# A change to a kernel

A Trainium2 kernel in Tile. Each change is traced through the code before it is run; then its result is given, and at the end why.

## The inputs

From the reference program:

~~~python
D_MODEL = 2048
BATCH = 1
SEQ = 256
DEPTH = 2
MEM_LEN = 256
N_HEADS = 12
MIX_WIDTH = 3 * D_MODEL // 4
HEAD_DIM = MIX_WIDTH // N_HEADS
DIFF_QK_DIM = HEAD_DIM // 2
N_KV_HEADS = 4
GQA_GROUP = N_HEADS // N_KV_HEADS
KV_WIDTH = N_KV_HEADS * HEAD_DIM
WINDOW = 128
BLOCK = 128
N_MEM_HEADS = 4
MEM_WIDTH = D_MODEL - MIX_WIDTH
MEM_HEAD_DIM = MEM_WIDTH // N_MEM_HEADS
D_FF = 4 * D_MODEL
N_BUCKETS = 32
MAX_DISTANCE = 128
RMS_EPS = 1e-6
NEG_INF = -1e30
N_LAYERS_A = (DEPTH + 1) // 2
N_LAYERS_B = DEPTH // 2
IN_A = 3 * MIX_WIDTH + MEM_WIDTH
IN_B = MIX_WIDTH + 2 * KV_WIDTH + MEM_WIDTH
kernel_name = "hybrid_diffattn_swa_sink_memxattn_encoder"
_drawn_inputs = setup_inputs
def setup_inputs(seed: int = 0) -> dict:
    key = jax.random.key(seed)
    ks = jax.random.split(key, 26)
    f32 = jnp.float32
    def w(k, shape, fan_in):
        return jax.random.normal(k, shape, f32) * fan_in ** -0.5
    def gain(k, shape):
        return 1.0 + 0.05 * jax.random.normal(k, shape, f32)
    x = jax.random.normal(ks[0], (BATCH, SEQ, D_MODEL), f32)
    mem = jax.random.normal(ks[1], (BATCH, MEM_LEN, D_MODEL), f32)
    offset = jax.random.randint(ks[2], (BATCH, 1), 0, 1024, dtype=jnp.int32)
    positions = offset + jnp.arange(SEQ, dtype=jnp.int32)[None, :]
    return {
        "x": x,
        "mem": mem,
        "positions": positions,
        "rel_bias": 0.5 * jax.random.normal(ks[3], (N_BUCKETS, N_HEADS), f32),
        "norm_attn": gain(ks[4], (DEPTH, D_MODEL)),
        "norm_mem": gain(ks[5], (DEPTH, D_MODEL)),
        "norm_mlp": gain(ks[6], (DEPTH, D_MODEL)),
        "w_in_a": w(ks[7], (N_LAYERS_A, D_MODEL, IN_A), D_MODEL),
        "a_q_norm": gain(ks[8], (N_LAYERS_A, DIFF_QK_DIM)),
        "a_k_norm": gain(ks[9], (N_LAYERS_A, DIFF_QK_DIM)),
        "a_lambda_q1": 0.1 * jax.random.normal(ks[10], (N_LAYERS_A, DIFF_QK_DIM), f32),
        "a_lambda_k1": 0.1 * jax.random.normal(ks[11], (N_LAYERS_A, DIFF_QK_DIM), f32),
        "a_lambda_q2": 0.1 * jax.random.normal(ks[12], (N_LAYERS_A, DIFF_QK_DIM), f32),
        "a_lambda_k2": 0.1 * jax.random.normal(ks[13], (N_LAYERS_A, DIFF_QK_DIM), f32),
        "a_subln": gain(ks[14], (N_LAYERS_A, HEAD_DIM)),
        "w_in_b": w(ks[15], (N_LAYERS_B, D_MODEL, IN_B), D_MODEL),
        "b_q_norm": gain(ks[16], (N_LAYERS_B, HEAD_DIM)),
        "b_k_norm": gain(ks[17], (N_LAYERS_B, HEAD_DIM)),
        "b_sink": 0.5 * jax.random.normal(ks[18], (N_LAYERS_B, N_HEADS), f32),
        "w_mem_kv": w(ks[19], (DEPTH, D_MODEL, 2 * MEM_WIDTH), D_MODEL),
        "m_q_norm": gain(ks[20], (DEPTH, MEM_HEAD_DIM)),
        "m_k_norm": gain(ks[21], (DEPTH, MEM_HEAD_DIM)),
        "w_out": w(ks[22], (DEPTH, MIX_WIDTH + MEM_WIDTH, D_MODEL), MIX_WIDTH + MEM_WIDTH),
        "w_up": w(ks[23], (DEPTH, D_MODEL, D_FF), D_MODEL),
        "w_down": w(ks[24], (DEPTH, D_FF, D_MODEL), D_FF),
    }
def setup_inputs(seed=0):
    import zlib
    import numpy as np
    out = dict(_drawn_inputs(seed))
    spreads = {}
    factors = {'norm_mem': 8.0,
     'a_lambda_q1': 8.0,
     'b_q_norm': 8.0,
     'b_k_norm': 8.0,
     'b_sink': 8.0,
     'm_q_norm': 8.0,
     'm_k_norm': 8.0,
     'a_lambda_q2': 3.134}
    for name, (base, spread) in spreads.items():
        noise = np.random.default_rng([zlib.crc32(name.encode()), seed]).standard_normal(out[name].shape)
        drawn = base * np.exp(spread * noise) if base else spread * noise
        out[name] = __import__('jax').numpy.asarray(drawn.astype(out[name].dtype))
    for name, factor in factors.items():
        out[name] = (out[name] * factor).astype(out[name].dtype)
    return out
~~~

## The kernel

This version passes the check below. Parts that the changes do not touch are left out, as marked.

~~~python
import math
from collections import deque
from contextlib import ExitStack
import numpy as np
import concourse.bacc as bacc
import concourse.bass as bass
import concourse.tile as tile
from concourse import mybir
from concourse._compat import with_exitstack
from concourse.bass_utils import run_bass_kernel_spmd
from concourse.masks import make_identity
F32 = mybir.dt.float32
# ... lines 13 to 17 left out
AX = mybir.AxisListType
P = 128
S = 256
D = 2048
KT = D // P
FF = 4 * D
EPS = 1e-6
NEG = -1e30
LOWEST = -3.0e38
GAP = 3
# ... lines 28 to 33 stand in the diff
ROWS_AT = 6
PREP_AT = 9
BGAP = 4
SCORED = 4
RES_AT = 8
RES_GAP = 1
SQ_WAIT = 3
# ... lines 41 to 52 stand in the diff
LAM_INIT = 0.8 - 0.6 * math.exp(-0.3 * 0)
G_ATTN, G_MEM, G_MLP = 0, 2 * KT, 4 * KT
G_AQ, G_AK, G_BQ, G_BK = 96, 97, 98, 99
G_MQ, G_MK, G_SUB = 100, 102, 104
NG = 105
R_SINK = 256
R_POS = 268
NR = 524
@with_exitstack
def trunk(ctx: ExitStack, tc: tile.TileContext, xin, xtok, memin, memtok, posrel, gcol, rows,
          w_a, w_b, w_mem, w_out, w_up, w_down, out):
    nc = tc.nc
    cp = ctx.enter_context(tc.tile_pool(name="cp", bufs=1))
    wp = ctx.enter_context(tc.tile_pool(name="wp", bufs=4))
    xp = ctx.enter_context(tc.tile_pool(name="xp", bufs=1))
    tp = ctx.enter_context(tc.tile_pool(name="tp", bufs=1))
    pp = ctx.enter_context(tc.tile_pool(name="pp", bufs=4, space=bass.MemoryType.PSUM))
    dp = ctx.enter_context(tc.tile_pool(name="dp", bufs=1, space=bass.MemoryType.DRAM))
    uid = [0]
    def nm(s):
        uid[0] += 1
        return f"{s}{uid[0]}"
    def bank(tag="aux"):
        return pp.tile([P, 512], F32, tag=tag, name=nm(tag))
    def quad(tag, shape=(P, 2, 2, 256), dt=F32R):
        return xp.tile(list(shape), dt, tag=tag, name=nm(tag), bufs={"x2": 8, "h2": 6, "blk": 10}[tag])
    class Halves:
        def __init__(self, tag_of=lambda pair: "x2"):
            self.tag_of = tag_of
            self.pairs = {}
        def __getitem__(self, k):
            return self.pairs[k // 2][:, k % 2]
        def new(self, k):
            if k // 2 not in self.pairs:
                self.pairs[k // 2] = quad(self.tag_of(k // 2))
            return self[k]
    def blk(shape, dt):
        return quad("blk", shape, dt)
    def big(shape):
        return xp.tile(shape, F32, tag="big", name=nm("big"), bufs=1)
    def t2k(shape, dt=F32):
        return tp.tile(shape, dt, tag="t2k", name=nm("t2k"), bufs=6)
    def t1k():
        return tp.tile([P, 256], F32, tag="t1k", name=nm("t1k"), bufs=4)
    def small(n):
        return tp.tile([P, n], F32, tag="sm", name=nm("sm"), bufs=36)
    def as32(t):
        return t.bitcast(F32)
    gc = cp.tile([P, NG], F32, name="gc")
    nc.scalar.dma_start(gc[:, 0:KT], gcol[:, 0:KT])
    xt = cp.tile([P, 2, D], F32, name="xt")
    nc.scalar.preload_act_table_set("natural_log_exp_and_others")
    ident = cp.tile([P, P], F32, name="ident")
    make_identity(nc, ident)
    ones = cp.tile([P, P], F32, name="ones")
    nc.vector.memset(ones, 1.0)
    warm = bank()
    for _ in range(WARM):
# ... lines 111 to 116 left out
    def inv_sqrt(dst, src, n):
        y = small(n)
        nc.scalar.activation(y, src, AF.Ln)
        nc.scalar.activation(y, y, AF.Exp, scale=-0.5)
        e = small(n)
        nc.vector.tensor_tensor(e, y, y, op=ALU.mult)
        nc.vector.scalar_tensor_tensor(e, e, -0.5, src, op0=ALU.mult, op1=ALU.mult)
        nc.vector.scalar_tensor_tensor(dst, e, 1.5, y, op0=ALU.add, op1=ALU.mult)
# ... lines 125 to 127 left out
    class Stage:
        def __init__(self, f, gap, after=None, light=False):
            self.f = f
            self.gap = gap
# ... lines 132 to 139 left out
    def Light(f, gap):
        return Stage(f, gap, gap, True)
    class Task:
        def __init__(self, stages, after=(), wait=0, gap=GAP, front=False):
            self.stages = deque(stages)
            self.after = list(after)
            self.gap = gap
            self.ready = clock[0] + wait
            tasks.insert(0 if front else len(tasks), self)
        def can(self):
            return all(not t.stages for t in self.after)
        def light(self):
            return getattr(self.stages[0], "light", False)
        def room(self):
            return getattr(self.stages[0], "room", lambda: True)()
        def step(self):
            done = self.stages.popleft()
            done()
            gap = getattr(done, "after", None)
            if gap is None:
                gap = getattr(self.stages[0], "gap", None) if self.stages else None
                gap = self.gap if gap is None else gap
            self.ready = clock[0] + gap
            if not self.stages:
                tasks.remove(self)
    def tick(n=1):
        clock[0] += 1
        for t in [t for t in tasks if t.light()]:
            if t.ready <= clock[0] and t.can():
                t.step()
        for _ in range(n):
            for t in tasks:
                if t.ready <= clock[0] and t.can() and t.room():
                    t.step()
                    break
    def flush(only=None):
        def left():
            return tasks if only is None else [t for t in only if t.stages]
        while left():
            t = left()[0]
            while not t.can():
                t = next(a for a in t.after if a.stages)
            t.step()
    weights = {"a": w_a, "b": w_b, "mem0": w_mem[0], "mem1": w_mem[1], "out0": w_out[0], "out1": w_out[1],
               "up0": w_up[0], "up1": w_up[1], "down0": w_down[0], "down1": w_down[1]}
    plan = deque()
    def plan_chunks(name, chunks):
        plan.extend((name, c, j) for c in chunks for j in range(8))
# ... lines 188 to 203 stand in the diff
    done = [None]
    sums = {}
    slots = deque()
    def raw_quad(name, shape, taken=None):
        if name.startswith("out"):
            return quad("blk", shape, F32)
        taken.append(slots.popleft())
# ... lines 211 to 216 stand in the diff
    def first_sum(a, first, upper):
        nc.vector.tensor_tensor(a, first.rearrange("p (a n) -> p a n", a=2), upper.unsqueeze(1).broadcast_to([P, 2, 512]), op=ALU.add)
    def make_sums(layer):
        name = f"down{layer}"
        def copy(h, j):
            made_in[name, h, j] = dp.tile([P, 2, 512], F32, name=nm("madesum"))
            after_piece(nc.gpsimd.dma_start(made_in[name, h, j].rearrange("p a n -> p (a n)"), weights[name][h, 2 * j]))
        def add(h, j):
            upper = weights[name][h, 2 * j + 1][:, 512:1024]
            nc.gpsimd.dma_start(made_in[name, h, j], upper.unsqueeze(1).broadcast_to([P, 2, 512]), accum_op=ALU.add)
        def after_piece(ins):
            tc.add_manual_dep(ins.ins, done[0].ins.name, mybir.DependencyInfo(mybir.DependencyClass.Sync, mybir.DependencyReason.DATA),
                              reason="behind a piece")
        def step(i):
            if i:
                add(*wanted[i - 1])
            if i < len(wanted):
                copy(*wanted[i])
        wanted = [(h, j) for h in range(2) for j in fast_pairs(name, h)]
        at = fetched[0] + SUM_AT[layer]
        for i in range(len(wanted) + 1):
            making.append((at, lambda i=i: step(i)))
            at += SUM_GAP if at < before_up[layer] else SUM_GAP_UP
    making = deque()
    fetched = [0]
    before_up = [i for i, (name, c, j) in enumerate(plan) if name.startswith("up") and (c, j) == (0, 0)]
    made_in = {}
    hidden_in, hids = {}, {}
    loaded = {}
    def load_pair(name, c, p, early=False):
        key = (name, c, p)
        if key in loaded or p not in fast_pairs(name, c) or early and len(slots) < 4:
            return
        src = weights[name][c]
        taken = []
        first = raw_quad(name, (P, 1024), taken)
        nc.sync.dma_start(first, src[2 * p])
        if key in made_in:
            a = raw_quad(name, (P, 2, 512), taken)
            nc.sync.dma_start(a, made_in[key])
            raw = t2k([P, 512])
            nc.sync.dma_start(raw, src[2 * p + 1][:, 0:512])
        else:
            a = None
            raw = raw_quad(name, (P, 1024), taken)
            nc.sync.dma_start(raw, src[2 * p + 1])
        loaded[key] = first, raw, a, taken
    def sum_pair(name, c, p):
        key = (name, c, p)
        first, raw, a, taken = loaded.pop(key)
# ... lines 267 to 270 left out
        nc.vector.tensor_tensor(b[:, 0, :], a[:, 1, :], first[:, 0:512], op=ALU.add)
        nc.vector.tensor_tensor(b[:, 1, :], b[:, 0, :], raw[:, 0:512], op=ALU.add)
        ah, al, bh, bl = [quad(sums_tag(key), (P, 2, 512)) for _ in range(4)]
        split(ah, al, a)
        split(bh, bl, b)
        sums[key] = (ah, al, bh, bl)
        slots.extend(taken)
    def load_hidden(k):
        if k in hidden_in and k not in hids:
            hids[k] = t2k([P, 512])
            nc.sync.dma_start(hids[k], hidden_in[k])
    def fetch(parts=1, lead=None):
        name, c, j = plan.popleft()
        src = weights[name][c, j]
        p = j // 2
        seven_ = p in fast_pairs(name, c)
        down = name.startswith("down")
        if seven_:
            load_pair(name, c, p)
# ... lines 290 to 300 stand in the diff
        if seven_:
            with tc.issue_after(done[0].ins):
                if j % 2 == 1:
                    split(hi[:, 0:512], lo[:, 0:512], raw[:, 0:512])
                    sum_pair(name, c, p)
                else:
                    split(hi, lo, raw)
        else:
            for i in range(parts):
                s = slice(i * n, (i + 1) * n)
                if lead is not None:
                    lead(i)
                behind[0] = nc.sync.dma_start(raw[:, s], src[:, s])
                done[0] = split(hi[:, s], lo[:, s], raw[:, s])
        ready.append(((name, c, j), hi, lo))
    def piece(name, c, j, lead=None):
        if lead is not None:
            fetch(2, lead)
            if j == 7:
                for _ in range(AHEAD):
                    fetch()
        else:
            while plan and len(ready) <= AHEAD:
                fetch()
        key, hi, lo = ready.popleft()
        assert key == (name, c, j), (key, name, c, j)
        fetched[0] += 1
        while making and making[0][0] <= fetched[0]:
            making.popleft()[1]()
        return hi, lo
    def split_gain(hi, lo, src, g):
        nc.scalar.activation(hi, src, AF.Copy, scale=g)
        nc.vector.scalar_tensor_tensor(lo, src, g, as32(hi), op0=ALU.mult, op1=ALU.subtract)
    def split(hi, lo, src):
        nc.scalar.copy(hi, src)
        return nc.vector.tensor_tensor(lo, src, as32(hi), op=ALU.subtract)
    def make_x2(X2, k, src, g):
        t = X2.new(k)
        split_gain(t[:, 0, :], t[:, 1, :], src, g)
    def chunk_sq(c):
        for t in range(2):
            junk = t2k([P, 512])
            nc.scalar.activation(junk, xt[:, t, c * 512:(c + 1) * 512], AF.Square, accum_out=ssq[:, t, c:c + 1])
    def mean_sq():
        e1 = small(2)
        nc.vector.tensor_reduce(e1, ssq, axis=AX.X, op=ALU.add)
        nc.vector.tensor_scalar(e1, e1, 1.0 / D, EPS, op0=ALU.mult, op1=ALU.add)
# ... lines 348 to 354 left out
    def to_features(c, X2, gain, tag):
        def two(i):
            pt = bank(tag)
            for dd in range(2):
                d = 4 * c + 2 * i + dd
                for t in range(2):
                    nc.tensor.transpose(out=pt[:, dd * S + t * P:dd * S + (t + 1) * P], in_=xt[:, t, d * P:(d + 1) * P], identity=ident)
            for dd in range(2):
                d = 4 * c + 2 * i + dd
                make_x2(X2, d, pt[:, dd * S:(dd + 1) * S], gc[:, gain + d:gain + d + 1])
        return Task([lambda: two(0), lambda: two(1)], wait=1, gap=1)
    def chunk_tok(w, c, X2, before=None, lead=None, steps=1):
        ps = [bank("mm") for _ in range(2)]
        for j in range(8):
            if before is not None:
                before(j)
            hi, lo = piece(w, c, j, lead and (lambda i: lead(2 * j + i)))
            for kk in range(2):
                for t in range(2):
                    k = 2 * j + kk
                    ws = slice(kk * 512, kk * 512 + 512)
                    xh = X2[k][:, 0, t * P:(t + 1) * P]
                    xl = X2[k][:, 1, t * P:(t + 1) * P]
                    nc.tensor.matmul(ps[t], lhsT=xh, rhs=hi[:, ws], start=(k == 0), stop=False)
                    nc.tensor.matmul(ps[t], lhsT=xh, rhs=lo[:, ws], start=False, stop=False)
                    nc.tensor.matmul(ps[t], lhsT=xl, rhs=hi[:, ws], start=False, stop=(k == KT - 1))
            tick(steps)
        return ps
    def chunk_out(w, c, nj, x2_of, tag, steps=1):
        ps = [bank(tag) for _ in range(4)]
        def cols(kk, o):
            return slice(kk * 512 + o * P, kk * 512 + (o + 1) * P)
        def hi_mm(o, k, hi, x2):
            nc.tensor.matmul(ps[o], lhsT=hi[:, cols(k % 2, o)], rhs=x2.rearrange("p a s -> p (a s)"),
                             start=(k == 0), stop=(k == 2 * nj - 1))
        def lo_mm(o, k, lo, x2):
            nc.tensor.matmul(ps[o][:, 256:512], lhsT=lo[:, cols(k % 2, o)], rhs=x2[:, 0, :], start=False, stop=False)
        for j in range(0, nj, 2):
            two = [piece(w, c, j + i) for i in range(2)]
            x2 = [x2_of(2 * j + i) for i in range(4)]
            if j == 0:
                for o in range(4):
                    hi_mm(o, 0, two[0][0], x2[0])
            for kk in range(4):
                for o in range(4):
                    lo_mm(o, 2 * j + kk, two[kk // 2][1], x2[kk])
            for kk in range(1 if j == 0 else 0, 4):
                for o in range(4):
                    hi_mm(o, 2 * j + kk, two[kk // 2][0], x2[kk])
            for _ in range(2):
                tick(steps)
        return ps
# ... lines 407 to 411 left out
    def one_of_eight(own, n, t, k, k_last, two, at):
        three(own[n][t], k == 0, k == k_last, lambda part: at(k % 2, t, part), two[(k + n) % 2], UPPER if n else LOWER)
    def differences(t2, h):
        v = t2k([P, 512])
        h4 = h.rearrange("p (a s) -> p a s", a=4)
        nc.vector.tensor_tensor(v[:, 0:256].rearrange("p (a s) -> p a s", a=2), h4[:, 0:4:3, :],
                                h4[:, 1:2, :].broadcast_to([P, 2, P]), op=ALU.subtract)
        nc.vector.tensor_tensor(v[:, 256:384], h[:, 384:512], v[:, 0:128], op=ALU.add)
        nc.vector.tensor_tensor(v[:, 384:512], h[:, 256:384], v[:, 256:384], op=ALU.subtract)
        split(t2[:, 0, :], t2[:, 1, :], v)
    def seven(own, side, first_, last_, two, sums2, at, t2):
        ah, al, bh, bl = [v.rearrange("p a n -> p (a n)") for v in sums2]
        def d(i):
            return lambda part: t2[:, part, i * P:(i + 1) * P]
        three(side[0], first_, last_, lambda part: at(0, 0, part), two[0], LOWER)
        three(own[0][0], False, False, lambda part: at(1, 0, part), two[1], LOWER)
        three(own[1][0], False, False, d(3), two[0], UPPER)
        three(side[1], first_, last_, d(0), (ah, al), UPPER)
# ... lines 430 to 446 stand in the diff
        hi = blk([P, 4, S], F32R)
        lo = blk([P, 4, S], F32R)
        def rows():
            ms = small(2 * nseg)
            rs = small(2 * nseg)
            for t in range(2):
                sq = t2k([P, 512])
                nc.scalar.activation(sq, ps[t], AF.Square)
                m = ms[:, t * nseg:(t + 1) * nseg]
                nc.vector.tensor_reduce(m, sq.rearrange("p (n d) -> p n d", d=dim), axis=AX.X, op=ALU.add)
                nc.vector.tensor_scalar(m, m, 1.0 / dim, st[:, t:t + 1], op0=ALU.mult, op1=ALU.add)
            inv_sqrt(rs, ms, 2 * nseg)
            for t in range(2):
                q = t2k([P, 512])
                nc.vector.tensor_tensor(q.rearrange("p (n d) -> p n d", d=dim), ps[t].rearrange("p (n d) -> p n d", d=dim),
                                        rs[:, t * nseg:(t + 1) * nseg].unsqueeze(2).broadcast_to([P, nseg, dim]), op=ALU.mult)
                qn.append(q)
        def tr():
            for t in range(2):
                pt = bank()
                for h in range(4):
                    nc.tensor.transpose(out=pt[:, h * P:(h + 1) * P], in_=qn[t][:, h * P:(h + 1) * P], identity=ident)
                ts = slice(t * P, (t + 1) * P)
                split_gain(hi[:, :, ts], lo[:, :, ts], pt.rearrange("p (h s) -> p h s", s=P), g)
        if not later:
            rows()
        return (hi, lo), Task([rows, tr][not later:], wait=WAIT, gap=WAIT)
# ... lines 474 to 476 left out
    def val_split(ps, st):
        hi = blk([P, 2, 512], F32R)
        lo = blk([P, 2, 512], F32R)
# ... lines 480 to 482 left out
    def transpose_p(p_of):
        pt = bank()
        for kt in range(2):
            for qt in range(2):
                nc.tensor.transpose(out=pt[:, kt * S + qt * P:kt * S + (qt + 1) * P], in_=p_of(qt)[:, kt * P:(kt + 1) * P], identity=ident)
        return pt
    def diff_head(hl, qT, kT, v, bias, H2, hg):
        box = {}
        def scores():
# ... lines 492 to 496 left out
            ps = [bank(), bank()]
# ... lines 498 to 504 left out
            for qt in range(2):
                s = t2k([P, 2, S])
                for c in range(2):
                    i = c * 2 + qt
                    nc.vector.tensor_tensor_reduce(s[:, c, :], ps[c][:, qt * S:(qt + 1) * S], bias[:, hg, qt, :], 1.0, LOWEST,
                                                   ALU.add, ALU.max, m[:, i:i + 1])
                    nc.vector.tensor_scalar_mul(nm_[:, i:i + 1], m[:, i:i + 1], -1.0)
                    nc.scalar.activation(s[:, c, :], s[:, c, :], AF.Exp, bias=nm_[:, i:i + 1], scale=1.0, accum_out=sm[:, i:i + 1])
                box["s"].append(s)
            box["sm"] = sm
        def weigh():
# ... lines 516 to 519 left out
            nc.vector.scalar_tensor_tensor(rho, sm[:, 0:2], neglam[:, 0:1], rec, op0=ALU.mult, op1=ALU.mult)
# ... lines 521 to 523 left out
        def values():
            scored[0] -= 1
            pt = transpose_p(lambda qt: box["s"][qt][:, 0, :])
# ... lines 527 to 551 left out
        def finish():
            pt = bank()
            for qt in range(2):
                nc.tensor.transpose(out=pt[:, qt * P:(qt + 1) * P], in_=box["on"][:, qt * P:(qt + 1) * P], identity=ident)
            make_x2(H2, hg, pt[:, 0:S], gs[:, 4:5])
        return Scores(scores), Light(weigh, 3), values, mix, finish
    def plain_head(hl, kl, qT, kT, v, bias, sink, H2, hg):
        box = {}
        def scores():
# ... lines 561 to 570 left out
            if bias is not None:
# ... lines 572 to 576 left out
                src = s
            else:
                src = ps.rearrange("p (a k) -> p a k", k=S)
# ... lines 580 to 591 left out
        def values():
            pt = transpose_p(lambda qt: box["s"][:, qt, :])
# ... lines 594 to 640 left out
    def bias_table():
        tab = tabs["pr"][:, 2:50]
        parts = []
        for i in range(3):
            part = cp.tile([P, 48], BF16, name=f"tab{i}")
# ... lines 646 to 687 left out
    def scalars():
        lv = rw[:, 0:256].rearrange("p (a b d) -> p a b d", a=2, b=2)
        pr = t1k()[:, 0:128].rearrange("p (a d) -> p a d", a=2)
        nc.vector.tensor_tensor(pr, lv[:, :, 0, :], lv[:, :, 1, :], op=ALU.mult)
        lm = small(2)
        nc.vector.tensor_reduce(lm, pr, axis=AX.X, op=ALU.add)
# ... lines 694 to 702 left out
    def mem_stats():
        msq = small(4)
        def load(i, box):
            box.append(quad("h2", (P, 1024), F32))
            with tc.issue_after(behind[0].ins):
                nc.sync.dma_start(box[0], memtok[:, i * 1024:(i + 1) * 1024])
        def square(i, box):
            nc.scalar.activation(box[0], box[0], AF.Square, accum_out=msq[:, i:i + 1])
        def means():
            e1 = small(2)
            nc.vector.tensor_reduce(e1, msq.rearrange("p (t a) -> p t a", a=2), axis=AX.X, op=ALU.add)
            nc.vector.tensor_scalar(e1, e1, 1.0 / D, EPS, op0=ALU.mult, op1=ALU.add)
# ... lines 715 to 717 left out
        for i in range(4):
            box = []
            parts.append(Task([Light(lambda i=i, box=box: load(i, box), 0), Light(lambda i=i, box=box: square(i, box), MEM_GAP)],
                              parts[-1:], wait=MEM_AT, gap=0))
        Task([Light(means, 0)], parts)
    def mem_part(layer, qm, qd, H2):
        M2 = Halves()
        box = {}
        def before(j):
            if j % 2 == 0:
                raw = quad("h2", (P, 4, S), F32)
                nc.sync.dma_start(raw, memin[:, 512 * j:512 * j + 1024].rearrange("p (k s) -> p k s", s=S))
                box["raw"] = raw
            for k in (2 * j, 2 * j + 1):
                src = box["raw"][:, k % 4, :]
                make_x2(M2, k, src, gc[:, G_MEM + layer * KT + k:G_MEM + layer * KT + k + 1])
        ps = chunk_tok(f"mem{layer}", 0, M2, before)
        kT, kd = norm_T(ps, mst, 4, gc[:, G_MK + layer:G_MK + layer + 1], layer == 0)
        vbox = [None, None]
        heads = [plain_head(h, h, qm, kT, vbox, None, None, H2, 12 + h) for h in range(4)]
        firsts = [Task(h[:1], (qd, kd)) for h in heads]
        ps = chunk_tok(f"mem{layer}", 1, M2)
        flush([kd])
        vbox[0], vbox[1] = val_split(ps, mst)
        for i, h in enumerate(heads):
            done_heads[12 + i] = Task(h[1:], [firsts[i]])
    done_heads = {}
    def out_proj(layer, H2):
        X2 = Halves()
        diffs = {}
        for half_ in range(2):
            tag, other = ("mm", "aux") if half_ == 0 else ("aux", "mm")
            own = [[bank(tag) for _ in range(2)] for _ in range(2)]
            fast = fast_pairs(f"out{layer}", half_)
            def add_to(n, t, src):
                c = 2 * half_ + n
                d = xt[:, t, c * 512:(c + 1) * 512]
                nc.vector.tensor_tensor(d, src, d, op=ALU.add)
            for j in range(8):
                flush([done_heads[2 * j], done_heads[2 * j + 1]])
                if j == fast[0]:
                    flush()
                    side = [bank(other) for _ in range(4)]
                two = [piece(f"out{layer}", half_, 2 * j + i) for i in range(2)]
                pair = H2.pairs[j]
                def at(kk, t, part):
# ... lines 764 to 774 stand in the diff
                    for kk in range(2):
                        for t in range(2):
                            for n in range(2):
                                one_of_eight(own, n, t, 2 * j + kk, KT - 1, two, at)
                else:
                    for n in range(2):
                        for t in range(2):
                            for kk in range(2):
                                one_of_eight(own, n, t, 2 * j + kk, KT - 1, two, at)
                if j == fast[-1]:
                    shared(side, add_to)
                for _ in range(2):
                    tick(2)
            for n in range(2):
                for t in range(2):
                    add_to(n, t, own[n][t])
                chunk_sq(2 * half_ + n)
                to_features(2 * half_ + n, X2, G_MLP + layer * KT, tag)
        return X2
    def mlp(layer, X2, last):
        hT = []
# ... lines 796 to 802 stand in the diff
        def keep(j):
            t2 = quad("h2", (P, 2, 512))
# ... lines 805 to 828 stand in the diff
        def h2_of(j):
# ... lines 830 to 836 stand in the diff
            chunks = (2 * half_, 2 * half_ + 1)
            fast = fast_pairs(f"down{layer}", half_)
            plain_last = max(j for j in range(fast[-1]) if j not in fast)
            def add_to(n, t, src, i=0):
                at = chunks[n] * 512 + i
                d = xt[:, t, at:at + src.shape[1]]
                nc.vector.scalar_tensor_tensor(d, src, r2[:, t:t + 1], d, op0=ALU.mult, op1=ALU.add)
                return at, d
            def finish(n, t, src, i=0):
                at, d = add_to(n, t, src, i)
                if last:
                    nc.sync.dma_start(out[:, t * D + at:t * D + at + src.shape[1]], d)
            def by_columns(n, t):
                for i in (0, 256):
                    part_ = bank("mm")[:, 0:256]
                    for j, two, at in held:
                        for kk in range(2):
                            three(part_, j == held[0][0] and kk == 0, j == held[-1][0] and kk == 1,
                                  lambda part: at(kk, t, part), two[(kk + n) % 2], slice(n * 512 + i, n * 512 + i + 256))
                    finish(n, t, part_, i)
            held = []
            for j in range(32):
                if j == fast[0]:
                    side = [bank("aux" if half_ == 0 else "mm") for _ in range(4)]
                two = [piece(f"down{layer}", half_, 2 * j + i) for i in range(2)]
                at = h2_of(j)
                if last and half_ == 1 and j >= 30:
                    held.append((j, two, at))
                    continue
                if j in fast:
                    t2 = quad("h2", (P, 2, 512))
                    nc.gpsimd.dma_start(t2, kept[j])
                    seven(ps, side, j == fast[0], j == fast[-1], two, sums.pop((f"down{layer}", half_, j)), at, t2)
                else:
                    for kk in range(2):
                        for t in range(2):
                            for n in range(2):
                                own_last = 2 * plain_last + 1 if last and half_ == 1 and n == t == 1 else 4 * KT - 1
                                one_of_eight(ps, n, t, 2 * j + kk, own_last, two, at)
                if j == fast[-1]:
# ... lines 877 to 884 stand in the diff
                        by_columns(n, t)
                        continue
                    for j, two, at in held:
                        for kk in range(2):
                            one_of_eight(ps, n, t, 2 * j + kk, 4 * KT - 1, two, at)
                    finish(n, t, ps[n][t])
                if not last:
                    chunk_sq(chunks[n])
                    to_features(chunks[n], N2, G_ATTN + KT, tag)
        return N2
    X2 = Halves()
    st0 = cp.tile([P, 4], F32, name="st0")
    xs = {}
    def load_x(k, n):
        if k % 4 == 0:
            xs[k // 4] = xp.tile([P, 4, S], F32, tag="h2", name=nm("xs"), bufs=6)
        nc.sync.dma_start(xs[k // 4][:, k % 4:k % 4 + n, :], xin[:, S * k:S * (k + n)].rearrange("p (k s) -> p k s", s=S))
    def load_residual(c):
        cs = slice(c * 512, (c + 1) * 512)
        with tc.issue_after(behind[0].ins):
            nc.sync.dma_start(xt[:, :, cs], xtok.rearrange("p (t d) -> p t d", t=2)[:, :, cs])
    def first(k):
        if k < SINGLE:
            load_x(k, 1)
        elif k % 2 == 0:
            load_x(k, 2)
        make_x2(X2, k, xs[k // 4][:, k % 4, :], gc[:, G_ATTN + k:G_ATTN + k + 1])
    bias = big([P, 12, 2, S])
    prep = Task([Light(load_rows, 0), Light(bias_distance, 0), Light(bias_float, PREP_AT - ROWS_AT)]
                + [Light(f, 1) for f in (bias_size, scalars, lambda: bias_steps(12, 16), lambda: bias_steps(23, 32),
                                         lambda: bias_steps(46, 64, 91), bias_side, bias_table)], wait=ROWS_AT, gap=1)
    rows_done = [Task([lambda i=i: bias_hot(i), lambda i=i: bias_rows(i, bias)], [prep], wait=BW, gap=BGAP) for i in range(8)]
    Task([lambda: bias_save(bias)], rows_done)
    H2 = Halves(lambda pair: "h2" if pair < 6 else "x2")
    make_sums(0)
    loads = Task([lambda c=c: load_residual(c) for c in range(4)], wait=RES_AT, gap=RES_GAP, front=True)
    for g in range(3):
        if g == 2:
            mem_stats()
        ps = chunk_tok("a", 6 + g, X2, lead=first if g == 0 else None)
        steps = 2 if g == 0 else 1
        v = blk([P, 2, 512], F32)
        if g == 0:
            for t in range(2):
                nc.scalar.copy(v[:, t, :], ps[t])
# ... lines 930 to 932 left out
            Task([lambda c=c: chunk_sq(c) for c in range(4)] + [start_stats], wait=SQ_WAIT, gap=1, front=True)
        else:
            val_f32(v, ps, st0)
        ps = chunk_tok("a", g, X2, steps=steps)
        qT, qd = norm_T(ps, st0, 8, gs[:, 0:1])
        ps = chunk_tok("a", 3 + g, X2)
        kT, kd = norm_T(ps, st0, 8, gc[:, G_AK:G_AK + 1])
        for h in range(4):
            done_heads[4 * g + h] = Task(diff_head(h, qT, kT, v, bias, H2, 4 * g + h), [qd, kd] + rows_done)
    ps = chunk_tok("a", 9, X2)
    qm, qd = norm_T(ps, st0, 4, gs[:, 2:3])
    mem_part(0, qm, qd, H2)
    X2 = out_proj(0, H2)
    X2 = mlp(0, X2, False)
    st1 = cp.tile([P, 4], F32, name="st1")
    H2 = Halves(lambda pair: "h2" if pair < 6 else "x2")
    bias = bias_load()
    make_sums(1)
    ps = chunk_tok("b", 3, X2, steps=2)
    row_stats(st1)
    kT, kd = norm_T(ps, st1, 4, gc[:, G_BK:G_BK + 1])
    ps = chunk_tok("b", 4, X2)
    vv = val_split(ps, st1)
    for g in range(3):
        ps = chunk_tok("b", g, X2)
        qT, qd = norm_T(ps, st1, 4, gs[:, 1:2])
        for h in range(4):
            n = 4 * g + h
            done_heads[n] = Task(plain_head(h, n // 3, qT, kT, vv, bias, rw[:, R_SINK + n:R_SINK + n + 1], H2, n), [qd, kd])
    ps = chunk_tok("b", 5, X2)
    qm, qd = norm_T(ps, st1, 4, gs[:, 3:4])
    mem_part(1, qm, qd, H2)
    X2 = out_proj(1, H2)
    mlp(1, X2, True)
    flush()
def _pieces(w):
    n, k, m = w.shape
    return np.ascontiguousarray(
        w.reshape(n, k // 256, 2, P, m // 512, 512).transpose(0, 4, 1, 3, 2, 5)).reshape(n, m // 512, k // 256, P, 1024)
def _pairs(w):
    n, k, m = w.shape
    b = w.reshape(n, k // 256, 2, P, m // 1024, 2, 512).transpose(0, 4, 1, 2, 5, 3, 6)
    a = np.stack([np.concatenate([b[:, :, :, 0, 0], b[:, :, :, 1, 1]], axis=-1),
                  np.concatenate([b[:, :, :, 1, 0], b[:, :, :, 0, 1]], axis=-1)], axis=3)
    return np.ascontiguousarray(a).reshape(n, m // 1024, k // 128, P, 1024)
# ... lines 978 to 982 left out
def _feature_major(x):
    return np.ascontiguousarray(x.reshape(S, KT, P).transpose(2, 1, 0)).reshape(P, KT * S)
def kernel(**inputs):
    a = {k: np.asarray(v) for k, v in inputs.items()}
    two = lambda v: np.concatenate([v, v], axis=1).T
    gcol = np.concatenate(
        [_cols(a["norm_attn"]), _cols(a["norm_mem"]), _cols(a["norm_mlp"]), two(a["a_q_norm"]), two(a["a_k_norm"]),
# ... lines 990 to 994 left out
    rows = np.concatenate([a["a_lambda_q1"], a["a_lambda_k1"], a["a_lambda_q2"], a["a_lambda_k2"], a["b_sink"], pos.reshape(1, S).view(np.float32)], axis=1)
    arrays = {
        "xin": _feature_major(a["x"][0]),
        "xtok": _token_major(a["x"][0]),
        "memin": _feature_major(a["mem"][0]),
        "memtok": _token_major(a["mem"][0]),
        "posrel": np.concatenate([pos.reshape(2, P).T.copy().view(np.float32), rel], axis=1),
        "gcol": gcol,
        "rows": rows,
        "w_a": _pieces(a["w_in_a"])[0],
# ... lines 1005 to 1011 stand in the diff
    feed, args = {}, []
    for name, v in arrays.items():
        v = np.ascontiguousarray(v)
        feed[f"in_{name}"] = v
        args.append(nc.dram_tensor(f"in_{name}", v.shape, mybir.dt.from_np(v.dtype), kind="ExternalInput").ap())
    out = nc.dram_tensor("out", (P, 2 * D), F32, kind="ExternalOutput").ap()
    with tile.TileContext(nc) as tc:
        trunk(tc, *args, out)
    r = run_bass_kernel_spmd(nc, [feed], core_ids=[0])
    y = np.asarray(r.results[0]["out"]).reshape(P, 2, D)
    return np.ascontiguousarray(y.transpose(1, 0, 2)).reshape(1, S, D)
~~~

## The check

Each version is built for the chip and then run in the instruction-level simulator with its race detector on. The run must end, and the outputs must be finite and agree with the reference within bounds. A version can fail by a data race, a semaphore race, a deadlock, NaN or inf, wrong values, a read of memory that it has not written, or a refusal by the build. The simulator fills memory that was never written with NaN and refuses most reads of bytes that still belong to an earlier tile. Tile gives a tile its slot at its first write; tiles of one tag take their slots in the order in which the code first writes them, while other ready work may be reordered; a deadlock over slots is found when the kernel is built.

## Change 1, to the kernel above

~~~diff
--- before.py
+++ after.py
@@ -28,6 +28,7 @@
 DIFF_AT = {5: 4, 4: 6}
 BW = 14
 OUT_FAST = ((5,), (4, 5))
+UP_FAST = (2, 4, 6)
 WAIT = 2
 MEM_AT = 3
 MEM_GAP = 3
@@ -41,12 +42,12 @@
 SINGLE = 4
 AHEAD = 2
 WARM = 10
-FAST = (1, 3, 5, 7, 9, 10, 12, 14, 16, 18, 19, 21, 23, 25, 27, 29)
-LATE = (3, 5, 7, 9, 11, 13, 15, 17, 19, 21, 23, 25, 27)
-AWAY = range(6, 12)
-LATE_BLK = (9, 13, 17, 21, 25)
+FAST = (2, 4, 6, 8, 10, 11, 13, 15, 16, 18, 20, 21, 23, 25, 27, 29)
+LATE = (2, 4, 6, 8, 10, 13, 15, 18, 20, 23, 25, 27, 29)
+AWAY = range(6, 14)
+LATE_BLK = (10, 15, 20, 25, 29)
 LOOK = 2
-KEEP_AFTER = (2, 6)
+KEEP_AFTER = (2, 5, 8, 11)
 SUM_AT = {0: 26, 1: 2}
 SUM_GAP = 5
 SUM_GAP_UP = 10
@@ -188,16 +189,18 @@
     def fast_pairs(name, h):
         if name.startswith("out"):
             return OUT_FAST[h]
+        if name.startswith("up"):
+            return UP_FAST
         if name.startswith("down"):
             return LATE if (name, h) == ("down0", 1) else FAST
         return ()
-    def plan_pairs(name, n):
-        plan.extend((name, h, j) for h in range(2) for j in range(2 * n))
+    def plan_pairs(name, n, halves=2):
+        plan.extend((name, h, j) for h in range(halves) for j in range(2 * n))
     for layer, (name, chunks) in enumerate((("a", (6, 0, 3, 7, 1, 4, 8, 2, 5, 9)), ("b", (3, 4, 0, 1, 2, 5)))):
         plan_chunks(name, chunks)
         plan_chunks(f"mem{layer}", range(2))
         plan_pairs(f"out{layer}", 8)
-        plan_chunks(f"up{layer}", range(16))
+        plan_pairs(f"up{layer}", 8, 8)
         plan_pairs(f"down{layer}", 32)
     ready = deque()
     behind = [None]
@@ -211,6 +214,8 @@
         t = taken[-1].rearrange("p k s -> p (k s)")
         return t.rearrange("p (a n) -> p a n", a=2) if len(shape) == 3 else t
     def sums_tag(key):
+        if key[0].startswith("up"):
+            return "h2"
         if key[0] == "down0" and key[1] == 1:
             return "blk" if key[2] in LATE_BLK else "x2"
         return "blk" if key[0].startswith("out") else "x2"
@@ -290,11 +295,13 @@
             raw = loaded[name, c, p][j % 2]
         else:
             raw = wp.tile([P, 1024], F32, tag="raw", name=nm("raw"))
-        if down and j % 2 == 0:
-            load_hidden(p)
+        if name.startswith(("up", "down")) and j % 2 == 0:
+            if down:
+                load_hidden(p)
             for i in range(1, LOOK + 1):
                 load_pair(name, c, p + i, True)
-            load_hidden(p + 1)
+            if down:
+                load_hidden(p + 1)
         hi = wp.tile([P, 1024], F32R, tag="hi", name=nm("hi"))
         lo = wp.tile([P, 1024], F32R, tag="lo", name=nm("lo"))
         n = 1024 // parts
@@ -430,17 +437,23 @@
         three(side[3], first_, last_, d(1), (ah, al), LOWER)
         three(side[2], first_, last_, d(2), (bh, bl), LOWER)
         three(own[0][1], False, False, lambda part: at(1, 1, part), (bh, bl), UPPER)
-    def shared(side, add_to):
+    def side_sums(side):
         q1, u2, u3, u4, u5 = [t2k([P, 512]) for _ in range(5)]
         nc.scalar.copy(q1, side[0])
         nc.vector.tensor_tensor(u2, side[2], q1, op=ALU.subtract)
         nc.vector.tensor_tensor(u4, side[1], u2, op=ALU.subtract)
         nc.vector.tensor_tensor(u3, u2, side[3], op=ALU.subtract)
         nc.vector.tensor_tensor(u5, u3, side[1], op=ALU.subtract)
-        add_to(0, 0, q1)
-        add_to(0, 1, u4)
-        add_to(1, 0, u3)
-        add_to(1, 1, u5)
+        return (q1, u4), (u3, u5)
+    def shared(side, add_to):
+        for n, of in enumerate(side_sums(side)):
+            for t, u in enumerate(of):
+                add_to(n, t, u)
+    def pair_differences(pair, t2):
+        src = as32(pair)
+        h = t2k([P, 512])
+        nc.vector.tensor_tensor(h.rearrange("p (k s) -> p k s", k=2), src[:, :, 0, :], src[:, :, 1, :], op=ALU.add)
+        differences(t2, h)
     def norm_T(ps, st, nseg, g, later=False):
         dim = 512 // nseg
         qn = []
@@ -764,11 +777,8 @@
                     return pair[:, kk, part, t * P:(t + 1) * P]
                 for i in [i for i, when in DIFF_AT.items() if half_ == 0 and when == j]:
                     flush([done_heads[2 * i], done_heads[2 * i + 1]])
-                    src = as32(H2.pairs[i])
-                    h = t2k([P, 512])
-                    nc.vector.tensor_tensor(h.rearrange("p (k s) -> p k s", k=2), src[:, :, 0, :], src[:, :, 1, :], op=ALU.add)
                     diffs[i] = blk([P, 2, 512], F32R)
-                    differences(diffs[i], h)
+                    pair_differences(H2.pairs[i], diffs[i])
                 if j in fast:
                     seven(own, side, j == fast[0], j == fast[-1], two, sums.pop((f"out{layer}", half_, j)), at, diffs[j])
                 elif j < 7:
@@ -796,7 +806,7 @@
         kept = {}
         wide = big([P, 6, 4, S])
         slots.clear()
-        slots.extend(wide[:, c - 6] for c in AWAY)
+        slots.extend(wide[:, i] for i in range(4))
         hidden_in.clear()
         def hidden(j):
             return hT[j // 2].rearrange("p k s -> p (k s)")[:, (j % 2) * 512:(j % 2) * 512 + 512]
@@ -805,24 +815,64 @@
             differences(t2, hidden(j))
             kept[j] = dp.tile([P, 2, 512], F32R, name=nm("kept"))
             nc.gpsimd.dma_start(kept[j], t2)
-        for c in range(16):
-            ps = chunk_out(f"up{layer}", c, 8, lambda k: X2[k], "mm" if c % 2 == 0 else "aux", 2 if c == 0 else 1)
-            if c == 0:
+        name = f"up{layer}"
+        apart = [wide[:, 4], wide[:, 5]]
+        diffs = {}
+        def own_add(own, u):
+            for n in range(2):
+                for t in range(2):
+                    nc.vector.tensor_tensor(u[n][t], own[n][t], u[n][t], op=ALU.add)
+        def to_hidden(q, n, u, i, tag):
+            c = 2 * q + n
+            if i == 0:
+                hT.append(blk([P, 4, S], F32))
+            pt = bank(tag)
+            for oo in range(2):
+                for t in range(2):
+                    o = 2 * i + oo
+                    nc.tensor.transpose(out=pt[:, oo * S + t * P:oo * S + (t + 1) * P], in_=u[n][t][:, o * P:(o + 1) * P], identity=ident)
+            j = 2 * c + i
+            nc.scalar.activation(hidden(j), pt, AF.Relu)
+            nc.scalar.activation(hidden(j), hidden(j), AF.Square)
+            if c in AWAY:
+                hidden_in[j] = dp.tile([P, 512], F32, name=nm("hid"))
+                nc.gpsimd.dma_start(hidden_in[j], hidden(j))
+            if any(j in fast_pairs(f"down{layer}", h) for h in range(2)):
+                Task([Light(lambda: keep(j), 0)], wait=KEEP_AFTER[2 * n + i])
+        for q in range(8):
+            tag, other = ("mm", "aux") if q % 2 == 0 else ("aux", "mm")
+            own = [[bank(tag) for _ in range(2)] for _ in range(2)]
+            for j in range(8):
+                if j == UP_FAST[0]:
+                    side = [bank(other) for _ in range(4)]
+                if q == 0 and j + 1 in UP_FAST:
+                    diffs[j + 1] = apart.pop().rearrange("p k s -> p (k s)").rearrange("p (a n) -> p a n", a=2).bitcast(F32R) if apart else quad("h2", (P, 2, 512))
+                    pair_differences(X2.pairs[j + 1], diffs[j + 1])
+                two = [piece(name, q, 2 * j + i) for i in range(2)]
+                pair = X2.pairs[j]
+                def at(kk, t, part):
+                    return pair[:, kk, part, t * P:(t + 1) * P]
+                if j in UP_FAST:
+                    seven(own, side, j == UP_FAST[0], j == UP_FAST[-1], two, sums.pop((name, q, j)), at, diffs[j])
+                elif j < 7:
+                    for kk in range(2):
+                        for t in range(2):
+                            for n in range(2):
+                                one_of_eight(own, n, t, 2 * j + kk, KT - 1, two, at)
+                else:
+                    for n in range(2):
+                        for t in range(2):
+                            for kk in range(2):
+                                one_of_eight(own, n, t, 2 * j + kk, KT - 1, two, at)
+                if j == UP_FAST[-1]:
+                    u = side_sums(side)
+                for _ in range(2):
+                    tick(2)
+            own_add(own, u)
+            if q == 0:
                 mlp_stats()
-            ht = wide[:, c - 6] if 6 <= c < 12 else blk([P, 4, S], F32)
-            for o in range(4):
-                t = t1k()
-                nc.scalar.copy(t, ps[o][:, 256:512])
-                nc.vector.tensor_tensor(t, ps[o][:, 0:256], t, op=ALU.add)
-                nc.vector.scalar_tensor_tensor(ht[:, o, :], t, 0.0, t, op0=ALU.max, op1=ALU.mult)
-            hT.append(ht)
-            if c in AWAY:
-                for i in range(2):
-                    hidden_in[2 * c + i] = dp.tile([P, 512], F32, name=nm("hid"))
-                    nc.gpsimd.dma_start(hidden_in[2 * c + i], hidden(2 * c + i))
-            for j in (2 * c, 2 * c + 1):
-                if any(j in fast_pairs(f"down{layer}", h) for h in range(2)):
-                    Task([Light(lambda j=j: keep(j), 0)], wait=KEEP_AFTER[j % 2])
+            Task([lambda q=q, u=u, n=n, i=i, tag=tag: to_hidden(q, n, u, i, tag) for n in range(2) for i in range(2)], wait=1, gap=0)
+        slots.extend(wide[:, i] for i in (4, 5))
         N2 = Halves()
         while making:
             making.popleft()[1]()
@@ -830,7 +880,6 @@
             t2 = quad("h2", (P, 2, 512))
             split(t2[:, 0, :], t2[:, 1, :], hids.pop(j) if j in hidden_in else hidden(j))
             return lambda kk, t, part: t2[:, part, kk * S + t * P:kk * S + (t + 1) * P]
-        flush()
         for half_ in range(2):
             tag = "mm" if half_ == 0 else "aux"
             ps = [[bank(tag) for _ in range(2)] for _ in range(2)]
@@ -877,8 +926,8 @@
                     shared(side, add_to)
                     if last and half_ == 1:
                         add_to(1, 1, ps[1][1])
-                tick()
-                tick()
+                for _ in range(2):
+                    tick(2)
             for n in range(2):
                 for t in range(2):
                     if held and n == t == 1:
@@ -1005,7 +1054,7 @@
         "w_b": _pieces(a["w_in_b"])[0],
         "w_mem": _pieces(a["w_mem_kv"]),
         "w_out": _pairs(a["w_out"]),
-        "w_up": _pieces(a["w_up"]),
+        "w_up": _pairs(a["w_up"]),
         "w_down": _pairs(a["w_down"]),
     }
     nc = bacc.Bacc("TRN2", target_bir_lowering=False, num_devices=1)
~~~

### Trace

1. Hunks in order.
 - `UP_FAST`, `FAST`, `LATE`, `AWAY`, `LATE_BLK`, `KEEP_AFTER`: schedule constants.
 - `fast_pairs`, `plan_pairs`: the up weights become 8 column chunks of 16 pieces.
 - `sums_tag`: the four sum tiles of an up pair go to tag "h2" (6 slots).
 - `fetch`: look-ahead `load_pair(name, c, p + i, True)` now runs for "up" names as well as "down".
 - `side_sums`, `pair_differences`: split out of `shared` and out of `out_proj`; tag "t2k" (6 slots).
 - `mlp`: `slots` starts with four slices of `wide`; slices 4 and 5 hold `diffs`, handed to `slots` after the up loop. The up loop uses PSUM tags "mm" and "aux", and `to_hidden` is a task.
 - `flush()` before down is removed; the down loop ticks with `tick(2)`.
 - `_pairs(a["w_up"])`: host layout.

2. Layout. `_pairs` gives (n, m//1024, k//128, P, 1024): for w_up, 8 chunks by 16 pieces. `plan_pairs(f"up{layer}", 8, 8)` queues h in 0..7 and j in 0..15, and the loop calls `piece(name, q, 2 * j + i)` with 2j+i at most 15. These agree, so the assert in `piece` holds.

3. PSUM. At q=0, `own` takes four "mm" banks and `side` four "aux" banks from j=2. At the end of `out_proj` half 1, `to_features` for columns 2 and 3 takes "aux" banks. Do these tasks come before `side`? They have wait=1 and gap=1. The first `tick(2)` of j=0 runs `two(0)` of both, and the second runs `two(1)` of both. So they are emitted before j=2, and pairs 4 to 7 of X2 exist by then. The first read of a pair ahead is `X2.pairs[j + 1]` at j=1, on pair 2, made earlier. The question closes on `return Task([lambda: two(0), lambda: two(1)], wait=1, gap=1)`.

4. q=1 has `own` in "aux" and `side` in "mm". The `to_hidden` task of q=0 takes "mm" banks: wait=1, gap=0, four stages, two per `tick(2)`, so it ends within j=0. `side` in "mm" starts at j=2. The last trip, q=7, has its `to_hidden` task in "aux" and runs inside down's j=0, while down's `side` in "aux" starts at `fast[0]` = 2. The removed `flush()` therefore leaves no gap here: in the down loop `h2_of` needs `hT[14]` from j=28 and `hT[15]` from j=30.

5. "t2k". `side_sums` takes five tiles; four outlive it until `to_hidden`, which is emitted within the next two ticks. The following `side_sums` comes at j=6 of the next q. No later-emitted reader stands behind its five allocations.

6. "h2". In the up phase `diffs[6]` holds one slot and the sums of one pair hold four, leaving one for `keep`. The sums of pair 4 are made in a fetch ahead during j=3, after `seven` of pair 2 is in the code, so their slots come free.

7. `slots`: who fills it when `load_pair` first runs for an "up" name? Pieces are fetched ahead with `while plan and len(ready) <= AHEAD: fetch()`, AHEAD = 2. At piece (out, 1, 14), `ready` holds 14 and 15, so one fetch occurs: (up, 0, 0). It runs inside `out_proj`, before `mlp` executes `slots.clear()` and `slots.extend(...)`.
 In that fetch j=0 and p=0, so the new condition `name.startswith(("up", "down")) and j % 2 == 0` holds, and `load_pair` is called early for p=1 (not in `UP_FAST`, returns) and p=2 (in `UP_FAST`).

8. Layer 0: `slots = deque()` is empty, so `early and len(slots) < 4` returns. Piece (up0, 0, 0) then fetches j=2 after `mlp` has filled four slots; pair 2 is loaded into slices of the new `wide`. Layer 0 is sound.

9. Layer 1: what does `slots` hold at piece (out1, 1, 14)? `mlp(0)` put in slices 0 to 3, then 4 and 5. Every `load_pair` takes two by `taken.append(slots.popleft())`, and `sum_pair` gives both back by `slots.extend(taken)`. The last fast pair of down0 is 29 in `LATE`; look-ahead past it finds no fast pair. So six slices are back at the end of layer 0. Attention and `out_proj` of layer 1 do not draw on them: `raw_quad` for "out" returns `quad("blk", shape, F32)`. No printed line clears the deque between `mlp(0)` and `mlp(1)`.
 Hence len(slots) is 6, the guard does not return, and `load_pair("up1", 0, 2, True)` pops two slices of layer 0's `wide`, then issues `nc.sync.dma_start(first, src[2 * p])` and the same for `raw`. Before the change the look-ahead needed `down`, whose first fetch comes after `slots.clear()`, so stale slices were never popped.

10. What does that access do? `wide` of layer 0 is a tile of tag "big", `bufs=1`. Layer 1's `bias = bias_load()` follows; its body is left out, so whether it takes "big" is not printed, though layer 0's `bias` is `big([P, 12, 2, S])` and the sizes match. Independently, `mlp(1)` calls `big([P, 6, 4, S])`, which needs the same single slot.
 The old `wide` can be released only after all its accessors. These now include the DMA in step 9, the splits `split(hi, lo, raw)` of pieces 4 and 5, and the reads in `sum_pair` of pair 2.

11. Does a cycle follow? If `bias` of layer 1 is in "big": its first write waits for the old `wide`. The reads of pair 2 in `sum_pair` write `a` and `b`, popped from `slots` and by then slices of the new `wide`, whose first write stands behind that of `bias` in the single "big" slot. That closes a cycle.
 Without `bias`: `sum_pair` puts the stale slices back with `slots.extend(taken)`, after `slots.clear()` had run. They are then popped for later pairs of q=0 or q=1 and on into down1. So accessors of the old tile stretch past q=0, while the new `wide` must first be written at q=0, j=1 by `pair_differences(X2.pairs[2], diffs[2])`, needed by `seven` at j=2. The later stale loads write weight pieces whose "hi", "lo" and "h2" slots come free only after those matmuls. The new tile waits on the old, and the old on the new.

12. Remaining places. `own_add` reads one PSUM operand and one SBUF operand on VectorE, which is legal. In `to_hidden`, the ScalarE Relu reads PSUM and writes SBUF, then squares; `nc.gpsimd.dma_start` reads SBUF only. `AWAY` reaches 13, so hT keeps eight "blk" slots of ten. Bitcasting a `wide` slice to F32R keeps its size of 4 bytes. No separate fault is seen.

13. Weighing. The early look-ahead for up1 in `out_proj(1)` pops slices of a tile whose only slot is wanted by later "big" tiles. It is certain on every schedule, since the fetch order is fixed by the code. Under Tile's ordering of slots it shows as a cycle in the build. A less likely form is a refused access to a tile already given up. Forecast: the build stops on a deadlock over the "big" slot.

Verdict before the run: it deadlocks (chance of passing: 5 in 100).

### Result

The version deadlocked.

~~~text
DeadlockException: Deadlock detected!
Tile big2289_10748 (needed by I-10749, InstDMACopy from kernel.py::691) is waiting for a slot of tag 'big' of pool 'xp' (bufs=1); all of that tag's slots are held by big978_4683.
Tile mm2546_11903 (needed by I-11911, InstMatmult from kernel.py::385) is waiting for a slot of tag 'mm' of pool 'pp' (bufs=4); all of that tag's slots are held by mm2408_11325, mm2409_11326, mm2478_11610, mm2479_11611.
Tile hi2560_11963 (needed by I-11966, InstTensorCopy from kernel.py::342) is waiting for a slot of tag 'hi' of pool 'wp' (bufs=4); all of that tag's slots are held by hi2521_11813, hi2527_11840, hi2549_11906, hi2555_11933.
Tile raw2584_12085 (needed by I-12088, InstDMACopy from kernel.py::320) is waiting for a slot of tag 'raw' of pool 'wp' (bufs=4); all of that tag's slots are held by raw2559_11962, raw2565_11989, raw2570_12017, raw2580_12058.
If the tiles on a line above must be live at the same time, raise bufs= for their tag or give some of them another tag.
  line 1067, in kernel: with tile.TileContext(nc) as tc:
~~~

## Trying a fix

Step 9 found it: `big978` is layer 0's `wide`, kept busy by the stale look-ahead for `up1`; `big2289`, likely the `bias_load()` tile, waits for it, so step 11's first branch applies. A repair must empty `slots` when `mlp(0)` ends, before any fetch for `up1`.

~~~diff
--- before.py
+++ after.py
@@ -941,4 +941,5 @@
                     chunk_sq(chunks[n])
                     to_features(chunks[n], N2, G_ATTN + KT, tag)
+        slots.clear()
         return N2
     X2 = Halves()
~~~

At `return N2` every down pair has been summed, so no later `sum_pair` returns an old slice. Layer 1 then meets an empty deque at (up1, 0, 0), as layer 0 does, and loads pair 2 only into the new `wide`. The old tile's last accessors lie in down0, before `bias_load()`. The remaining risk is a second fault, in the values or in down1's half 1, which runs `FAST` instead of `LATE`; its sums need at most eight "x2" slots. Chance of passing: 82 in 100.

The patched version was refused by the build.

~~~text
DOES NOT COMPILE: [INTERNAL_ERROR] [NCC_INLA001] Unhandled exception with message: === BIR verification failed ===
Reason: Instruction output is consumed by FP32r matmult I-4844 but is not rounded to FP32r
Instruction: I-4689
Opcode: DMACopy
Instruction Source: (DMACopy: I-4689)Source Kernel "kernel:"File "kernel.py",line 258
Output index: 0
Argument AP:
Access Pattern: [[6144,128],[1,1024]]
Offset: 0
Memory Location: {big978_4683}@SB<0,86400>(128x24576)#Internal DebugInfo: <big978_4683||[128, 6, 4, 256]>
[cut]
~~~

### A second try, on top of the first

The first fault is gone: the build now passes slot allocation and stops in BIR verification, on a fault the deadlock hid. The message, cut at its end, says that DMA I-4689 writes 1024 elements at offset 0 of `big978_4683`, layer 0's `wide`, and that FP32r matmul I-4844 consumes it unrounded. Offset 0 is slice 0, a raw weight slot. The matmuls of `seven` read `diffs[2]` and `diffs[4]`, bitcast from slices 5 and 4. The ranges are disjoint, so the verifier evidently judges the whole memory location. Step 12 passed that bitcast by size alone; the `apart` lines set it off. A repair must put both differences in F32R tiles of their own. Tag "blk" already serves `out_proj` so. `diffs[6]` stays in "h2", since a third "blk" tile would leave one slot for the `AWAY` chunks.

~~~diff
--- before.py
+++ after.py
@@ -817,5 +817,4 @@
             nc.gpsimd.dma_start(kept[j], t2)
         name = f"up{layer}"
-        apart = [wide[:, 4], wide[:, 5]]
         diffs = {}
         def own_add(own, u):
@@ -847,5 +846,5 @@
                     side = [bank(other) for _ in range(4)]
                 if q == 0 and j + 1 in UP_FAST:
-                    diffs[j + 1] = apart.pop().rearrange("p k s -> p (k s)").rearrange("p (a n) -> p a n", a=2).bitcast(F32R) if apart else quad("h2", (P, 2, 512))
+                    diffs[j + 1] = blk([P, 2, 512], F32R) if j + 1 < UP_FAST[-1] else quad("h2", (P, 2, 512))
                     pair_differences(X2.pairs[j + 1], diffs[j + 1])
                 two = [piece(name, q, 2 * j + i) for i in range(2)]
~~~

No printed matmul reads `wide` any more, and `split` writes both new tiles as F32R. The risk is the "blk" count: six kept chunks and two differences leave two of ten slots for `AWAY` chunks. Their `keep` tasks are emitted within about 13 of a chunk's 16 ticks, before the next pair is allocated. The differences end with q=7, before chunks 14 and 15 need slots. Wrong values or a race in the simulator remain possible, since no run has reached it yet. Chance of passing: 80 in 100.

The patched version passed the check.

The run confirms both patches together, in the build and in the simulator; it was not run on a chip. The clear cures the slot cycle and gives up only the early load of up1's pair 2 during `out_proj(1)`. The new tiles cure the refusal at two "blk" slots. In slices 5 and 4 the matmuls already read only what `split` had written as F32R, so the second patch meets the verifier's rule and changes no value that they read. That `bias_load()` makes the waiting tile was a guess at left-out lines. The `slots.clear()` at the start of `mlp` is now redundant, and slices 4 and 5 idle until the up loop ends.

## Why change 1 failed

The first rule is step 9's: a slice left in `slots` is still part of layer 0's `wide`, and every new use of it delays the release of a tag with `bufs=1`. Before change 1 the test on `down` protected these lines, since the first down fetch comes after the clear in `mlp`.

The second rule comes from the verifier's message: what an FP32r matmul consumes may not be written unrounded by a DMA from a kernel input, as I-4689 does, and, since the slice 0 named there is disjoint from the slices that the matmuls read, the slices of one tile evidently count as one location. Before the change `wide` held F32 hidden chunks, which `keep` read for its differences and a DMA copied to `hidden_in`, and later raw weights, which `fetch` and `sum_pair` turned into other tiles; no printed matmul read it.

On a chip. The build stops while the instructions are being ordered, so no program exists and nothing reaches a chip.

The trace in hindsight. The forecast of a deadlock over "big" was right; steps 7, 9 and the first branch of step 11 decided it and hold. Step 10 left open whether `bias_load` takes "big"; the message's line for the waiting big tile makes the first branch likely, and the second was not the one met.

Step 12 is wrong where it passes the bitcast of a `wide` slice to F32R on its size of 4 bytes. The build refused it once the deadlock was gone, and the patched version passes with those differences in F32R tiles.

One count in step 5 is off without touching the verdict: `to_hidden` is not emitted within the next two ticks. `side_sums` runs at j=6, and the four ticks of j=6 and j=7 come before the two of the next q in which `to_hidden` runs.

To carry over. When a prefetch condition is widened to an earlier phase, check what the shared slot list holds at its first call in every layer, not only the first: an access through an entry left from the previous layer's tile keeps that tile alive. When a slice of a shared tile is bitcast to F32R for a matmul, check who writes the other slices too, not only the element size.
